# A change to a kernel

A Trainium2 kernel in raw Bass. Each change is traced through the code before it is run; then its result is given, and at the end why.

## The inputs

From the reference program:

~~~python
D_MODEL = 1024
BATCH = 1
SEQ = 512
DEPTH = 2
CHUNK = 64
N_META = 16
Q_BLOCK = 128
DIFF_HEADS = 4
DIFF_HEAD_DIM = 64
DIFF_V_DIM = 2 * DIFF_HEAD_DIM
FOX_HEADS = 8
FOX_HEAD_DIM = 64
DIFF_QK_W = DIFF_HEADS * 2 * DIFF_HEAD_DIM
DIFF_V_W = DIFF_HEADS * DIFF_V_DIM
FOX_W = FOX_HEADS * FOX_HEAD_DIM
EVEN_IN_W = 2 * DIFF_QK_W + DIFF_V_W + 3 * FOX_W + FOX_HEADS
EVEN_MIX_W = DIFF_V_W + FOX_W
RET_HEADS = 4
RET_QK_DIM = D_MODEL // RET_HEADS
RET_V_DIM = 2 * RET_QK_DIM
RET_QK_W = RET_HEADS * RET_QK_DIM
RET_V_W = RET_HEADS * RET_V_DIM
RET_IN_W = 2 * RET_QK_W + 2 * RET_V_W
D_FF = 4 * D_MODEL
N_EVEN = (DEPTH + 1) // 2
N_ODD = DEPTH // 2
DEEPNORM_ALPHA = (2 * DEPTH) ** 0.25
DEEPNORM_BETA = (8 * DEPTH) ** -0.25
LN_EPS = 1e-5
RMS_EPS = 1e-6
F32 = jnp.float32
DEPTH_2 = 1
ATT_HEADS = 16
ATT_HEAD_DIM = 64
KV_LATENT = 128
IDX_HEADS = 8
IDX_DIM = 64
TOPK_MAX = 256
REL_BUCKETS = 32
REL_MAX_DIST = 128
SSM_INNER = 2 * D_MODEL
SSM_HEAD_DIM = 64
SSM_GROUPS = 4
def setup_inputs(seed=0):
    out = dict(first_inputs(seed))
    for name, value in second_inputs(seed + 1).items():
        if name != "x":
            out[name + "_2"] = value
    return out
def setup_inputs(seed=0):
    import zlib
    import numpy as np
    out = dict(_drawn_inputs(seed))
    spreads = {}
    factors = {'diff_lambda': 8.0,
     'diff_subln_g': 5.836,
     'kv_norm_2': 5.481,
     'conv_ssm_b_2': 20.222,
     'conv_ffn_b_2': 8.0,
     'd_skip_2': 4.689,
     'ssm_norm_2': 5.379,
     'norm_ffn_2': 3.436}
    for name, (base, spread) in spreads.items():
        noise = np.random.default_rng([zlib.crc32(name.encode()), seed]).standard_normal(out[name].shape)
        drawn = base * np.exp(spread * noise) if base else spread * noise
        out[name] = __import__('jax').numpy.asarray(drawn.astype(out[name].dtype))
    for name, factor in factors.items():
        out[name] = (out[name] * factor).astype(out[name].dtype)
    return out
~~~

## The kernel

This version passes the check below. Parts that the changes do not touch are left out, as marked.

~~~python
import math
from contextlib import ExitStack
import concourse.bass as bass
import numpy as np
from concourse import mybir
ALU = mybir.AluOpType
ACT = mybir.ActivationFunctionType
F32 = mybir.dt.float32
F32R = mybir.dt.float32r
P = 128
D = 1024
KT = D // P
META = 16
SEQ = 512
T = META + SEQ
HALF = T // 2
QT = SEQ // P
NEG = -1.0e30
FILL = -3.0e38
FIRST_MIN = 3.0e38
ALPHA = 4.0 ** 0.25
LN_EPS = 1e-5
RMS_EPS = 1e-6
LAM_INIT = 0.8 - 0.6 * math.exp(-0.3 * 0)
DIFF_HEADS, FOX_HEADS, RET_HEADS = 4, 8, 4
ATT_HEADS, IDX_HEADS = 16, 8
SSM_GROUPS, HEADS_PER_GROUP = 4, 8
FFN2 = 2816 // P
SKEW = 641 * P
RING = 4
AHEAD = RING - 1
# ... lines 32 to 43 left out
FIRST_CHUNK, FIRST_TILE = {}, {}
_c = _t = 0
for _n, _k in STAGES:
    FIRST_CHUNK[_n], FIRST_TILE[_n] = _c, _t
    _c += _k
# ... lines 49 to 61 stand in the diff
class Step:
    def __init__(self, start, i=0, stride=0):
        self.start, self.i, self.stride = start, i, stride
    def plus(self, k):
        return Step(self.start + k, self.i, self.stride)
    def over(self, n):
        assert self.stride % n == 0
        return Step(self.start // n, self.i, self.stride // n)
    def mod(self, n):
        assert self.stride % n == 0
        return self.start % n
    def at(self, factor=1, plus=0):
        fixed = self.start * factor + plus
        return fixed + self.i * (self.stride * factor) if self.stride else fixed
def loop(eng, n, unroll, body, peel=0, tail=0, chains=()):
# ... lines 77 to 81 left out
        before = [chain.count for chain, _ in chains]
# ... lines 83 to 87 left out
        for (chain, per_step), first in zip(chains, before):
# ... lines 89 to 93 left out
def wait(eng, sem, value):
    if not isinstance(value, int) or value > 0:
        eng.wait_ge(sem, value)
class Chain:
    def __init__(self, sem):
        self.sem, self.count, self.turn = sem, 0, 0
    def mark(self, ins):
        ins.then_inc(self.sem, 1)
        self.count += 1
    def settle(self, eng):
        eng.wait_ge(self.sem, self.turn + self.count)
# ... lines 105 to 113 left out
def program(nc, x_in, weights, params, tables, lam_in, w_uk, w_uv, rel, line, skewed, cum_dram, acum_dram, merged_dram, kept_dram, gate_dram, out):
    with ExitStack() as ctx:
        def sb(name, shape, dt=F32):
            return ctx.enter_context(nc.sbuf_tensor(name, shape, dt))
        def sem(name):
            return ctx.enter_context(nc.semaphore(name))
# ... lines 120 to 123 left out
        x_hi = sb("x_hi", [P, KT, T], F32R)
        x_lo = sb("x_lo", [P, KT, T], F32R)
        ident = sb("ident", [P, P])
# ... lines 127 to 131 left out
        par = sb("par", [P, PARAMS])
        small = sb("small", [P, 64])
        shared = nc.sbuf_base
        placed = {}
        def at(name, shape, dt=F32, start=None):
            off = placed["next"] if start is None else start
            off = (off + 31) // 32 * 32
            size = int(np.prod(shape[1:])) * 4
            assert off + size <= nc.sbuf_usable_end, (name, off + size, nc.sbuf_usable_end)
            placed["next"] = off + size
            return nc.alloc_sbuf_tensor_at(name, shape, dt, offset=off)
        ps = ctx.enter_context(nc.psum_tensor("ps", [P, 8, 512], F32))
        flat = ps[:, :, :].rearrange("p b n -> p (b n)")
        def bank(b, n=1024, rows=slice(0, P)):
            return flat[rows, b * 512:b * 512 + n]
# ... lines 147 to 149 left out
        chunk_done = sem("chunk_done")
        evicted = [sem(f"evicted{s}") for s in range(2)]
        dve_own, act_own = sem("dve_own"), sem("act_own")
        dve_chain, act_chain = Chain(dve_own), Chain(act_own)
        loaded = sem("loaded")
        x_landed = [sem(f"x_landed{n}") for n in range(4)]
        def tiles_out(eng, tile):
            for s in range(2):
                wait(eng, evicted[s], (tile - s + 1) // 2)
        def stream_weights(sp):
            def body(g):
# ... lines 161 to 164 left out
                src = weights[one(g), :, :].rearrange("g p n -> p (g n)")
                sp.dma_start(raw[:, s, :, :].rearrange("p k n -> p (k n)"), src).then_inc(landed[s], 16)
            loop(sp, TOTAL_CHUNKS, RING, body, peel=1)
        def split_hi(act, g):
            if not g.stride and g.start >= TOTAL_CHUNKS:
                return
            s = g.mod(RING)
            act.wait_ge(landed[s], g.over(RING).at(16, 16))
            wait(act, chunk_done, g.at(plus=1 - RING))
            nc.scalar.activation(w_hi[:, s], raw[:, s], ACT.Copy).then_inc(hi_ready, 1)
        def split_lo(dve, g):
            if not g.stride and g.start >= TOTAL_CHUNKS:
                return
            s = g.mod(RING)
            dve.wait_ge(hi_ready, g.at(plus=1))
            nc.vector.tensor_tensor(w_lo[:, s], raw[:, s], w_hi[:, s], ALU.subtract).then_inc(lo_ready, 1)
        def tile_out(tile, wide):
            s = tile.mod(2)
            return ps[:, 2 * s:2 * s + 2, 0:HALF] if wide else ps[:, 2 * s:2 * s + 1, 0:SEQ]
        def halves(ap, wide):
            return ap[:, 0:T].rearrange("p (h n) -> p h n", h=2) if wide else ap[:, META:T].rearrange("p (h n) -> p h n", h=1)
        def chunk_products(pe, name, t, act_hi, act_lo, wide, nk=8, k0=0, start=True, stop=True, ready=None, ks=None):
            kg = KGROUPS.get(name, 1)
            g = t.plus(FIRST_CHUNK[name])
            tile = t.over(kg).plus(FIRST_TILE[name])
            s = g.mod(RING)
            ks = ks or range(nk)
            pe.wait_ge(lo_ready, g.at(plus=1))
            if start and ks[0] == 0:
                wait(pe, evicted[tile.mod(2)], tile.over(2).at())
            o = tile_out(tile, wide)
            parts = [(h, slice(h * HALF, (h + 1) * HALF)) for h in range(2)] if wide else [(0, slice(META, T))]
            for k in ks:
                if ready:
                    pe.wait_ge(ready[0], ready[1] + k0 + k + 1)
                for n, (w, a) in enumerate(((w_hi, act_hi), (w_hi, act_lo), (w_lo, act_hi))):
                    for h, cols in parts:
                        last = nc.tensor.matmul(o[:, h, :], w[:, s, k], a[:, k0 + k, cols],
                                                start=start and k == 0 and n == 0, stop=stop and k == nk - 1 and n == 2)
            if ks[-1] == nk - 1:
                last.then_inc(chunk_done, 1)
# ... lines 206 to 213 left out
        def side_stage(eng, split, name, evict, chains=(), peel=0, unroll=4, tail=0):
# ... lines 215 to 272 left out
        for i, at_step in enumerate(dense_step):
# ... lines 274 to 770 left out
        def inverse_root(act, parts, out, done, eps=RMS_EPS):
            e = 12 if eps == LN_EPS else 13
            for o, i in parts:
                ins = nc.scalar.activation(o, i, ACT.Ln, bias=small[:, e:e + 1])
            act_chain.mark(ins)
            act_chain.settle(act)
            nc.scalar.activation(out, out, ACT.Exp, scale=-0.5).then_inc(done, 1)
        class Norm:
# ... lines 779 to 822 left out
            def dve(self, dve):
# ... lines 824 to 831 left out
                for k in range(KT + 2):
                    if k < KT:
                        o, i = self.xc[:, k, self.c0:T], xc[:, k, self.c0:T]
                        if self.b is not None:
                            ins = nc.vector.tensor_tensor(o, i, self.rt[:, self.c0:T], ALU.mult)
                        else:
                            ins = nc.vector.scalar_tensor_tensor(o, i, par[:, self.g + k:self.g + k + 1], self.rt[:, self.c0:T],
# ... lines 839 to 991 left out
        def ret_act(act, h):
            name = f"ret{h}"
            for c in range(12):
# ... lines 995 to 1000 left out
                src = tile_out(u, wide)
# ... lines 1002 to 1032 left out
        def ret_dve(dve, h):
# ... lines 1034 to 1057 left out
            for e in range(4):
                dve.wait_ge(ret_weighed, 4 * h + e + 1)
                if e == 0:
                    wait(dve, ret_hi_s, 4 * h)
                    wait(dve, ret_lo_s, 4 * h)
                nc.vector.tensor_copy(ro[:, e], bank(6 + e % 2, SEQ)).then_inc(ret_copied, 1)
        def ret_gate_dve(dve, h):
# ... lines 1065 to 1068 left out
            for e in range(4):
                nc.vector.tensor_tensor(ro[:, e], ro[:, e], rg[:, e], ALU.mult).then_inc(ret_gated, 1)
        def ret_lo_dve(dve, h):
            for e in range(4):
                dve.wait_ge(ret_hi_s, 4 * h + e + 1)
                nc.vector.tensor_tensor(ret_lo[:, 4 * (h % 2) + e, META:T], ro[:, e], ret_hi[:, 4 * (h % 2) + e, META:T],
                                        ALU.subtract).then_inc(ret_lo_s, 1)
# ... lines 1076 to 1102 left out
        ln10 = Norm("ln10", FIRST_TILE["up1a"], False, PARAM["ln_g"] + 16, PARAM["ln_b"] + 16)
        mlp1 = Mlp(1, False)
        ln11 = Norm("ln11", FIRST_TILE["latq"], False, PARAM["ln_g"] + 24, PARAM["ln_b"] + 24, last=True)
        rms_mix = Norm("rms_mix", FIRST_TILE["latq"], False, PARAM["norm_mix"], eps=RMS_EPS)
# ... lines 1107 to 1131 stand in the diff
        key_rt = at("key_rt", [P, SEQ])
        iq = at("iq", [P, 4, SEQ])
# ... lines 1134 to 1155 stand in the diff
            a = P * i * (i + 1) // 2
            return slice(a, a + P * (i + 1))
# ... lines 1158 to 1180 stand in the diff
        def keep_tiles(act, name, dst, func=ACT.Copy, scale=1.0, rows=P, n=None):
            def keep(tile, done):
                act.wait_ge(chunk_done, done)
                u = tile.plus(FIRST_TILE[name])
                o = dst[0:rows, one(tile), 0:SEQ] if len(dst.shape) == 3 else dst[0:rows, :].rearrange("p (a n) -> p a n", a=1)
                nc.scalar.activation(o, tile_out(u, False)[0:rows], func, scale=scale).then_inc(evicted[u.mod(2)], 1)
            side_stage(act, split_hi, name, keep)
# ... lines 1188 to 1203 stand in the diff
        def kept_split(eng, n, split):
            split(eng, Step(KEPT_CHUNK + n + AHEAD))
        def kept_act(act, n):
# ... lines 1207 to 1213 stand in the diff
            pe_stage(pe, "latq", x_hi, x_lo, False, ready=rms_mix.ready)
            pe_stage(pe, "latc", x_hi, x_lo, False)
# ... lines 1216 to 1221 stand in the diff
            pe.wait_ge(key_squared, 1)
# ... lines 1223 to 1272 stand in the diff
                kept_split(act, n, split_hi)
                kept_act(act, n)
# ... lines 1275 to 1285 stand in the diff
            for n in range(3 * IDX_HEADS):
# ... lines 1287 to 1293 stand in the diff
                else:
                    dve.wait_ge(idx_added, n)
                    nc.vector.scalar_tensor_tensor(s, r, w, s, ALU.mult, ALU.add).then_inc(idx_added, 1)
                if h == IDX_HEADS - 1:
# ... lines 1298 to 1305 stand in the diff
                    dve_chain.mark(nc.vector.max(top[:, i - 1], select[:, sel_cols(i)]))
                dve_chain.settle(dve)
                for i in range(1, QT):
# ... lines 1309 to 1456 stand in the diff
        def att_merge_dve(dve):
            def gated(tile, done):
                dve.wait_ge(chunk_done, done)
# ... lines 1460 to 1477 left out
        for bufs, n, shape in ((xs, "xs1", [P, 4, SEQ]), (b_row, "b_row1", [P, SEQ]), (c_row, "c_row1", [P, SEQ])):
# ... lines 1479 to 1501 left out
        (dt_a, acum_ready, acum_out, ssm_loaded, dt_turned, dt_kept, conv_done, conv_silu, ssm_turned, seg_args, dec_args,
         seg_exp, dec_exp, abc_exp, y_ready, end_ready, y_done, abc_used, z_ready, u_done, u_sq, ssm_var, ssm_root,
         u_norm, u_hi_s, u_lo_s, zeroed, m_sum, m_hi_s, m_lo_s) = (
            sem(n) for n in ("dt_a", "acum_ready", "acum_out", "ssm_loaded", "dt_turned", "dt_kept", "conv_done", "conv_silu",
# ... lines 1506 to 1511 left out
        def ssm_loads(pool):
# ... lines 1513 to 1520 left out
            for n in range(SSM_GROUPS * CH):
# ... lines 1522 to 1524 left out
                src = bass.AP(tensor=acum_dram.tensor, offset=8 * g * SEQ + c * P, ap=[[0, P], [SEQ, 8], [1, P]])
# ... lines 1526 to 1544 left out
        def dt_act(act):
# ... lines 1546 to 1549 left out
            act_chain.mark(nc.scalar.activation(dt_row[:, 0:1], tile_out(u, False)[0:32], ACT.Identity,
                                                bias=par[0:32, PARAM["dt_bias"]:PARAM["dt_bias"] + 1]))
# ... lines 1552 to 1740 left out
        def convolve(dve, dst, taps, col, src, bias, done, begun=False):
# ... lines 1742 to 2063 left out
    def cols(m, c0, n, rows=(0, 1024)):
# ... lines 2065 to 2082 left out
        for half in range(2):
# ... lines 2084 to 2131 left out
def pack_params(w):
# ... lines 2133 to 2145 left out
    put("conv_ssm_b", w["conv_ssm_b_2"].reshape(24, P))
    put("ssm_norm", w["ssm_norm_2"].reshape(16, P))
    put("d_skip", np.repeat(w["d_skip_2"][0], 64).reshape(16, P))
    put("dt_bias", w["dt_bias_2"])
# ... lines 2150 to 2156 stand in the diff
    def put(name, a):
        out[:a.shape[0], TABLE[name]:TABLE[name] + a.shape[1]] = a
    r, m = np.arange(P)[:, None], np.arange(P)[None]
# ... lines 2160 to 2177 left out
def kernel(**inputs):
# ... lines 2179 to 2182 left out
    arrays = {
        "x_by_feature": np.ascontiguousarray(tokens.T.reshape(KT, P, T).transpose(1, 0, 2)),
        "weights": pack(w),
# ... lines 2186 to 2192 stand in the diff
    nc = _bacc.Bacc("TRN2", target_bir_lowering=False, num_devices=1)
    args = [nc.dram_tensor(f"in_{k}", a.shape, F32, kind="ExternalInput").ap() for k, a in arrays.items()]
    line = nc.dram_tensor("bias_line", (ATT_HEADS, 640), F32, kind="Internal").ap()
    skewed = nc.dram_tensor("bias_skewed", (ATT_HEADS, SKEW), F32, kind="Internal").ap()
# ... lines 2197 to 2200 left out
    kept = nc.dram_tensor("streamed_kept", (len(KEPT), P, SEQ), F32, kind="Internal").ap()
# ... lines 2202 to 2205 left out
~~~

## The check

Each version is built for the chip and then run in the instruction-level simulator with its race detector on. The run must end, and the outputs must be finite and agree with the reference within bounds. A version can fail by a data race, a semaphore race, a deadlock, NaN or inf, wrong values, a read of memory that it has not written, or a refusal by the build. The simulator fills memory that was never written with NaN and refuses most reads of bytes that still belong to an earlier tile. The race detector takes semaphore waits and drains, with what follows from them, as order. Queue order serves between TensorE's matmuls and transposes, except in the row-tile case below; on another engine it does not order a compute instruction's write after an earlier compute instruction's read, whatever the distance. It also counts as data races, when nothing orders them, two engines on one PSUM bank and 32-partition quadrant, reads included; two matmuls from different row tiles of one tiling mode into one bank and quadrant; and two Pool instructions in which different Q7 cores both read or both write the same 16 partitions, the cores being counted from each operand's start partition. A wait on an engine's compute instruction covers its earlier compute instructions. Most reads of SBUF or PSUM bytes last written under another tensor's name are refused, padding included.

## Change 1, to the kernel above

~~~diff
--- before.py
+++ after.py
@@ -49,13 +49,12 @@
     _t += 2 * _k if _n.startswith(("so", "eo")) else _k // KGROUPS.get(_n, 1)
 TOTAL_CHUNKS, TOTAL_TILES = _c, _t
 KEPT = [(n, t) for n in ("z1", "z2", "gate_ssm_a") for t in range(4)]
-KEPT_EARLY = 3
+KEPT_EARLY = 9
 PARAM = {}
 _c = 0
 for _n, _k in [("ln_g", 32), ("ln_b", 32), ("subln_g", 1), ("f_bias", 1), ("norm_mix", 8), ("norm_ffn", 8),
                ("norm_final", 8), ("kv_norm", 1), ("conv_ssm_w", 96), ("conv_ssm_b", 24), ("ssm_norm", 16),
-               ("d_skip", 16), ("dt_bias", 1), ("a_log", 1), ("conv_ffn_w", 132), ("conv_ffn_b", 44),
-               ("rel_far", 16)]:
+               ("d_skip", 16), ("dt_bias", 1), ("a_log", 1), ("conv_ffn_w", 132), ("conv_ffn_b", 44)]:
     PARAM[_n] = _c
     _c += _k
 PARAMS = _c
@@ -1107,25 +1106,26 @@
         placed["next"] = shared
         merged = at("merged", [P, KT, SEQ])
         after_merged = placed["next"]
-        lq = nc.alloc_sbuf_tensor_at("lq", [P, KT, SEQ], F32, offset=shared)
+        kv = nc.alloc_sbuf_tensor_at("kv", [P, 3, 2, SEQ], F32, offset=shared)
+        bias_near = nc.alloc_sbuf_tensor_at("bias_near", [P, 4, 2 * P], F32, offset=shared + 3 * 2 * SEQ * 4)
+        i_relu = nc.alloc_sbuf_tensor_at("i_relu", [P, 4, SEQ], F32, offset=shared)
         key_row = at("key_row", [P, SEQ])
-        key_tok = at("key_tok", [P, QT, P])
         wuk = at("wuk", [P, 8, P])
         wuv = at("wuv", [P, 8, P])
         select = at("select", [P, 1280])
+        dsa_causal = at("dsa_causal", [P, P])
+        att_start = placed["next"]
         att_hi = at("att_hi", [P, KT, T], F32R)
+        lq = nc.alloc_sbuf_tensor_at("lq", [P, KT, T], F32, offset=att_start)
+        gate_start = placed["next"]
         att_lo = at("att_lo", [P, KT, T], F32R)
         kept = at("kept", [P, 2, SEQ])
         dsa_work = placed["next"]
-        bias_near = at("bias_near", [P, 2, 2 * P])
-        q_lat = at("q_lat", [P, 2, SEQ])
-        d_buf = at("d_buf", [P, 4, SEQ])
-        d_norm = at("d_norm", [P, 4, SEQ])
-        d_turn = at("d_turn", [P, 2, SEQ])
-        att_lat = at("att_lat", [P, 2, SEQ])
+        combo = at("combo", [P, 2, 1280])
+        d_buf = at("d_buf", [P, 3, 2, SEQ])
+        d_turn = at("d_turn", [P, 2, 2, SEQ])
         d_stat = at("d_stat", [P, 3, 64])
-        dsa_causal = at("dsa_causal", [P, P])
-        gate_made = nc.alloc_sbuf_tensor_at("gate_made", [P, KT, SEQ], F32, offset=dsa_work - 4 * (2 * SEQ + KT * T))
+        gate_made = nc.alloc_sbuf_tensor_at("gate_made", [P, KT, SEQ], F32, offset=gate_start)
         gate = nc.alloc_sbuf_tensor_at("gate", [P, KT, SEQ], F32, offset=dsa_work)
         key_raw = at("key_raw", [P, SEQ], start=dsa_work)
         key_sq = at("key_sq", [P, SEQ])
@@ -1134,22 +1134,22 @@
         ik = at("ik", [P, SEQ])
         iw_row = at("iw_row", [IDX_HEADS, SEQ])
         iw = at("iw", [P, QT, IDX_HEADS])
-        i_relu = at("i_relu", [P, 2, SEQ])
         top = at("top", [P, 3, 8])
         bucket = at("bucket", [32, 640])
         rel_sb = at("rel_sb", [32, ATT_HEADS])
         line_sb = at("line_sb", [ATT_HEADS, 640])
-        (dsa_loaded, line_done, line_kept, line_out, key_squared, key_mean, key_root, key_ready,
-         key_turned, idx_turned, idx_kept, idx_scored, idx_relu, idx_added, selected) = (
-            sem(n) for n in ("dsa_loaded", "line_done", "line_kept", "line_out", "key_squared", "key_mean",
-                             "key_root", "key_ready", "key_turned", "idx_turned", "idx_kept", "idx_scored", "idx_relu",
+        line_rel = at("line_rel", [ATT_HEADS, 640])
+        (dsa_loaded, line_done, line_copied, line_kept, line_out, key_squared, key_mean, key_root, key_ready,
+         idx_turned, idx_kept, idx_scored, idx_relu, idx_added, selected) = (
+            sem(n) for n in ("dsa_loaded", "line_done", "line_copied", "line_kept", "line_out", "key_squared", "key_mean",
+                             "key_root", "key_ready", "idx_turned", "idx_kept", "idx_scored", "idx_relu",
                              "idx_added", "selected"))
-        (ql_done, ql_kept, d_scored, d_biased, d_expd, d_normed, d_turned, d_kept, d_weighed, lat_kept, att_done, att_hi_s,
+        (kv_done, kv_kept, combo_ready, d_scored, d_biased, d_expd, d_normed, d_turned, d_kept, d_weighed, att_hi_s,
          att_lo_s) = (
-            sem(n) for n in ("ql_done", "ql_kept", "d_scored", "d_biased", "d_expd", "d_normed", "d_turned", "d_kept",
-                             "d_weighed", "lat_kept", "att_done", "att_hi_s", "att_lo_s"))
+            sem(n) for n in ("kv_done", "kv_kept", "combo_ready", "d_scored", "d_biased", "d_expd", "d_normed", "d_turned",
+                             "d_kept", "d_weighed", "att_hi_s", "att_lo_s"))
         skew_out = sem("skew_out")
-        near_in = [sem(f"near_in{n}") for n in range(2)]
+        near_in = [sem(f"near_in{n}") for n in range(4)]
         gate_out, gate_in = sem("gate_out"), sem("gate_in")
         kept_out = [sem(f"kept_out{n}") for n in range(2)]
         def sel_cols(i):
@@ -1158,23 +1158,44 @@
         def dsa_loads(pool):
             pool.wait_ge(norm_lo, rms_mix.lo_at)
             for dst, src in ((bucket[:], tables[0:32, TABLE["bucket"]:TABLE["bucket"] + 640]), (rel_sb[:], rel),
-                             (wuk[:], w_uk), (wuv[:].rearrange("p a n -> p (a n)"), w_uv),
+                             (wuk[:].rearrange("p a n -> p (a n)"), w_uk), (wuv[:].rearrange("p a n -> p (a n)"), w_uv),
                              (dsa_causal[:], tables[:, TABLE["causal"]:TABLE["causal"] + P])):
                 pool.dma_start(dst, src).then_inc(dsa_loaded, 16)
             pool.wait_ge(line_kept, 1)
-            pool.dma_start(line, line_sb[:]).then_inc(line_out, 16)
+            pool.dma_start(line, line_rel[:]).then_inc(line_out, 16)
             pool.wait_ge(line_out, 16)
             for h in range(ATT_HEADS):
                 src = bass.AP(tensor=line.tensor, offset=h * 640 + 256, ap=[[0, P], [1, 384]])
                 dst = bass.AP(tensor=skewed.tensor, offset=h * SKEW + 256, ap=[[641, P], [1, 384]])
                 pool.dma_start(dst, src).then_inc(skew_out, 16)
             pool.wait_ge(skew_out, 16 * ATT_HEADS)
+            def near_load(h):
+                if h >= 4:
+                    pool.wait_ge(combo_ready, 8 * (h // 2 - 1))
+                src = bass.AP(tensor=skewed.tensor, offset=h * SKEW + 383, ap=[[640, P], [1, 2 * P]])
+                pool.dma_start(bias_near[:, h % 4], src).then_inc(near_in[h % 4], 16)
+            for h in range(4):
+                near_load(h)
             pool.wait_ge(selected, 1)
-            for h in range(ATT_HEADS):
-                if h >= 2:
-                    pool.wait_ge(d_biased, 4 * (h - 1))
-                src = bass.AP(tensor=skewed.tensor, offset=h * SKEW + 383, ap=[[640, P], [1, 2 * P]])
-                pool.dma_start(bias_near[:, h % 2], src).then_inc(near_in[h % 2], 16)
+            for half in range(2):
+                for i in (2, 3):
+                    far = slice(sel_cols(i).start, sel_cols(i).stop - 2 * P)
+                    nc.gpsimd.tensor_copy(combo[:, half, far], select[:, far])
+            for k in range(ATT_HEADS // 2):
+                for i in range(QT):
+                    for half in range(2):
+                        h, p = 2 * k + half, 2 * (QT * k + i) + half
+                        stop = sel_cols(i).stop
+                        near = slice(stop - min(2, i + 1) * P, stop)
+                        if i == 0:
+                            pool.wait_ge(near_in[h % 4], 16 * (h // 4 + 1))
+                        if k:
+                            pool.wait_ge(d_biased, p - 7)
+                        nc.gpsimd.tensor_tensor(combo[:, half, near], select[:, near],
+                                                bias_near[:, h % 4, 2 * P - (near.stop - near.start):2 * P], ALU.add).then_inc(combo_ready, 1)
+                for h in (2 * k + 4, 2 * k + 5):
+                    if h < ATT_HEADS:
+                        near_load(h)
             pool.wait_ge(att_lo_s, KT)
             pool.wait_ge(gate_out, 16)
             pool.dma_start(gate[:].rearrange("p k n -> p (k n)"), gate_dram).then_inc(gate_in, 16)
@@ -1188,16 +1209,22 @@
         def tile_kept(eng, name, n=1):
             tiles_out(eng, FIRST_TILE[name] + n)
         KEPT_CHUNK, KEPT_TILE = FIRST_CHUNK[KEPT[0][0]], FIRST_TILE[KEPT[0][0]]
-        ND = ATT_HEADS * QT
+        ND = ATT_HEADS // 2 * QT
         later = len(KEPT) - KEPT_EARLY
-        fill_step = {(KEPT_EARLY + n, k): 1 + (8 * n + k) * (ND - 2) // (8 * later) for n in range(later) for k in range(KT)}
+        FILLS = 3
+        fill_at = {(KEPT_EARLY + n, k): FILLS + (8 * n + k) * FILLS * (ND - 2) // (8 * later) for n in range(later) for k in range(KT)}
+        fill_step = {piece: slot // FILLS for piece, slot in fill_at.items()}
+        def kept_out_at(n):
+            return ps[:, 6:7, 0:SEQ] if n >= KEPT_EARLY else tile_out(Step(KEPT_TILE + n), False)
         def kept_pe(pe, n, k):
             ck, u = KEPT_CHUNK + n, KEPT_TILE + n
             if k == 0:
                 pe.wait_ge(lo_ready, ck + 1)
                 pe.wait_ge(evicted[u % 2], u // 2)
+                if n >= KEPT_EARLY:
+                    tiles_out(pe, u)
             for i, (w, a) in enumerate(((w_hi, x_hi), (w_hi, x_lo), (w_lo, x_hi))):
-                last = nc.tensor.matmul(ps[:, 2 * (u % 2), 0:SEQ], w[:, ck % RING, k], a[:, k, META:T],
+                last = nc.tensor.matmul(kept_out_at(n)[:, 0, :], w[:, ck % RING, k], a[:, k, META:T],
                                         start=k == 0 and i == 0, stop=k == KT - 1 and i == 2)
             if k == KT - 1:
                 last.then_inc(chunk_done, 1)
@@ -1207,7 +1234,7 @@
             u = KEPT_TILE + n
             act.wait_ge(chunk_done, KEPT_CHUNK + n + 1)
             wait(act, kept_out[n % 2], 16 * (n // 2))
-            nc.scalar.activation(kept[:, n % 2:n % 2 + 1], tile_out(Step(u), False), ACT.Copy).then_inc(evicted[u % 2], 1)
+            nc.scalar.activation(kept[:, n % 2:n % 2 + 1], kept_out_at(n), ACT.Copy).then_inc(evicted[u % 2], 1)
             act.wait_ge(evicted[u % 2], u // 2 + 1)
             act.dma_start(kept_dram[n], kept[:, n % 2]).then_inc(kept_out[n % 2], 16)
         def select_pe(pe):
@@ -1216,6 +1243,10 @@
             pe_stage(pe, "idxq", x_hi, x_lo, False)
             pe_stage(pe, "idxk", x_hi, x_lo, False)
             pe_stage(pe, "idxw", x_hi, x_lo, False)
+            def gate_pieces(first, stop):
+                for r in range(first, stop):
+                    chunk_products(pe, "gate_att", Step(r // KT), x_hi, x_lo, False, ks=[r % KT])
+            gate_pieces(0, GATE_LEAD)
             pe.wait_ge(dsa_loaded, 5 * 16)
             nc.tensor.matmul(flat[0:ATT_HEADS, 3072:3584], rel_sb[:], bucket[:, 0:512], start=True, stop=True)
             nc.tensor.matmul(flat[0:ATT_HEADS, 3584:3712], rel_sb[:], bucket[:, 512:640], start=True, stop=True).then_inc(line_done, 1)
@@ -1223,50 +1254,71 @@
             nc.tensor.matmul(bank(4, SEQ), ones_h[:], key_sq[:], start=True, stop=True).then_inc(key_mean, 1)
             tiles_out(pe, FIRST_TILE["gate_att"])
             for j in range(QT):
-                last = nc.tensor.transpose(flat[:, 1024 + 8 * j:1024 + 8 * j + 8], iw_row[:, j * P:(j + 1) * P], ident[0:8, 0:8])
+                last = nc.tensor.transpose(flat[:, 2560 + 8 * j:2560 + 8 * j + 8], iw_row[:, j * P:(j + 1) * P], ident[0:8, 0:8])
             last.then_inc(idx_turned, 1)
-            for n in range(3 * IDX_HEADS):
-                i, h = 1 + n // IDX_HEADS, n % IDX_HEADS
-                rows = slice(64 * (h % 2), 64 * (h % 2) + 64)
-                if n < 2:
-                    pe.wait_ge(idx_kept, 1)
-                else:
-                    pe.wait_ge(idx_relu, n - 1)
-                nc.tensor.matmul(bank(2 + n % 2, P * (i + 1)), iq[rows, h // 2, i * P:(i + 1) * P], ik[rows, 0:P * (i + 1)],
-                                 start=True, stop=True).then_inc(idx_scored, 1)
-            pe.wait_ge(key_ready, 1)
-            for j in range(QT):
-                last = nc.tensor.transpose(flat[:, 2560 + j * P:2560 + (j + 1) * P], key_row[:, j * P:(j + 1) * P], ident[:])
-            last.then_inc(key_turned, 1)
-            pe.wait_ge(idx_relu, 3 * IDX_HEADS)
-            for t in range(KT):
+            for m in range(IDX_PAIRS):
+                i, q = 1 + m // 4, m % 4
+                if m == 1:
+                    pe.wait_ge(line_copied, 1)
+                if m >= 2:
+                    pe.wait_ge(idx_relu, 2 * (m - 1))
+                for half in range(2):
+                    rows = slice(64 * half, 64 * half + 64)
+                    nc.tensor.matmul(bank(idx_bank(2 * m + half), P * (i + 1)), iq[rows, q, i * P:(i + 1) * P], ik[rows, 0:P * (i + 1)],
+                                     start=True, stop=True).then_inc(idx_scored, 1)
+                gate_pieces(gate_before(m), gate_before(m + 1))
+            for t in range(GATE_MIXED, KT):
                 chunk_products(pe, "gate_att", Step(t), x_hi, x_lo, False)
+                if t == KT - 2:
+                    pe.wait_ge(key_ready, 1)
+                    pe.wait_ge(idx_relu, 2 * IDX_PAIRS)
+                    d_kv(pe, 0)
             for n in range(KEPT_EARLY):
                 for k in range(KT):
                     kept_pe(pe, n, k)
+        IDX_PAIRS = 3 * IDX_HEADS // 2
+        GATE_LEAD, GATE_MIXED = 4, 3
+        def gate_before(m):
+            return GATE_LEAD + (GATE_MIXED * KT - GATE_LEAD) * m // IDX_PAIRS
+        def gate_done_by(t):
+            return min(m for m in range(IDX_PAIRS + 1) if gate_before(m) >= KT * (t + 1))
+        def idx_bank(n):
+            return (1, 3, 6, 7)[n % 4]
+        def gate_keep(act, t):
+            u = FIRST_TILE["gate_att"] + t
+            act.wait_ge(chunk_done, FIRST_CHUNK["gate_att"] + t + 1)
+            nc.scalar.activation(gate_made[:, t:t + 1], tile_out(Step(u), False), ACT.Sigmoid).then_inc(evicted[u % 2], 1)
+        def gate_split(eng, t, split):
+            split(eng, Step(FIRST_CHUNK["gate_att"] + t + AHEAD))
         def select_act(act):
-            keep_tiles(act, "latq", lq, scale=0.125)
+            keep_tiles(act, "latq", lq[:, :, META:T], scale=0.125)
             keep_tiles(act, "latc", key_raw)
             keep_tiles(act, "idxq", iq)
             keep_tiles(act, "idxk", ik)
             keep_tiles(act, "idxw", iw_row, rows=IDX_HEADS)
             tile_kept(act, "latc")
             nc.scalar.activation(key_sq[:], key_raw[:], ACT.Square).then_inc(key_squared, 1)
+            gate_split(act, 0, split_hi)
             act.wait_ge(line_done, 1)
-            nc.scalar.activation(line_sb[:], flat[0:ATT_HEADS, 3072:3712], ACT.Copy).then_inc(line_kept, 1)
-            act.wait_ge(key_mean, 1)
-            inverse_root(act, [(key_rt[:], bank(4, SEQ))], key_rt[:], key_root)
-            for n in range(3 * IDX_HEADS):
-                i = 1 + n // IDX_HEADS
-                act.wait_ge(idx_scored, n + 1)
-                if n >= 2:
-                    act.wait_ge(idx_added, n - 1)
-                nc.scalar.activation(i_relu[:, n % 2, 0:P * (i + 1)], bank(2 + n % 2, P * (i + 1)), ACT.Relu).then_inc(idx_relu, 1)
-            for t in range(KT):
-                u = FIRST_TILE["gate_att"] + t
-                split_hi(act, Step(FIRST_CHUNK["gate_att"] + t + AHEAD))
-                act.wait_ge(chunk_done, FIRST_CHUNK["gate_att"] + t + 1)
-                nc.scalar.activation(gate_made[:, t:t + 1], tile_out(Step(u), False), ACT.Sigmoid).then_inc(evicted[u % 2], 1)
+            nc.scalar.activation(line_sb[:], flat[0:ATT_HEADS, 3072:3712], ACT.Copy).then_inc(line_copied, 1)
+            for m in range(IDX_PAIRS):
+                i = 1 + m // 4
+                for n in (2 * m, 2 * m + 1):
+                    act.wait_ge(idx_scored, n + 1)
+                    if n >= 4:
+                        act.wait_ge(idx_added, n - 3)
+                    nc.scalar.activation(i_relu[:, n % 4, 0:P * (i + 1)], bank(idx_bank(n), P * (i + 1)), ACT.Relu).then_inc(idx_relu, 1)
+                for t in range(GATE_MIXED - 1):
+                    if gate_done_by(t) == m + 1:
+                        gate_keep(act, t)
+                        gate_split(act, t + 1, split_hi)
+            for t in range(GATE_MIXED - 1, KT):
+                gate_keep(act, t)
+                if t + 1 < KT:
+                    gate_split(act, t + 1, split_hi)
+                if t == GATE_MIXED:
+                    act.wait_ge(key_mean, 1)
+                    inverse_root(act, [(key_rt[:], bank(4, SEQ))], key_rt[:], key_root)
             tiles_out(act, FIRST_TILE["gate_att"] + KT)
             act.dma_start(gate_dram, gate_made[:].rearrange("p k n -> p (k n)")).then_inc(gate_out, 16)
             for n in range(KEPT_EARLY):
@@ -1275,11 +1327,11 @@
         def select_dve(dve):
             for name in ("latq", "latc", "idxq", "idxk", "idxw"):
                 only_split(dve, split_lo, name)
-            dve.wait_ge(key_root, 1)
-            g = par[:, PARAM["kv_norm"]:PARAM["kv_norm"] + 1]
-            nc.vector.scalar_tensor_tensor(key_row[:], key_raw[:], g, key_rt[:], ALU.mult, ALU.mult).then_inc(key_ready, 1)
+            gate_split(dve, 0, split_lo)
+            dve.wait_ge(line_copied, 1)
+            nc.vector.tensor_scalar(line_rel[:], line_sb[:], line_sb[:, 0:1], None, ALU.subtract).then_inc(line_kept, 1)
             dve.wait_ge(idx_turned, 1)
-            nc.vector.tensor_copy(iw[:].rearrange("p a n -> p (a n)"), flat[:, 1024:1056]).then_inc(idx_kept, 1)
+            nc.vector.tensor_copy(iw[:].rearrange("p a n -> p (a n)"), flat[:, 2560:2592]).then_inc(idx_kept, 1)
             dve.wait_ge(idx_kept, 1)
             dve.wait_ge(dsa_loaded, 5 * 16)
             nc.vector.tensor_copy(select[:, 0:P], dsa_causal[:])
@@ -1287,7 +1339,7 @@
                 i, h = 1 + n // IDX_HEADS, n % IDX_HEADS
                 w = iw[:, i, h:h + 1]
                 s = select[:, sel_cols(i)]
-                r = i_relu[:, n % 2, 0:P * (i + 1)]
+                r = i_relu[:, n % 4, 0:P * (i + 1)]
                 dve.wait_ge(idx_relu, n + 1)
                 if h == 0:
                     nc.vector.tensor_scalar(s, r, w, None, ALU.mult).then_inc(idx_added, 1)
@@ -1298,8 +1350,12 @@
                     dve.wait_ge(idx_added, n + 1)
                     d = select[:, sel_cols(i).stop - P:sel_cols(i).stop]
                     dve_chain.mark(nc.vector.tensor_tensor(d, d, dsa_causal[:], ALU.add))
-            split_after = {1: 0, 2: 1, 4: 2, 5: 3, 7: 4, 8: 5, 9: 6, 11: 7, 12: 8, 13: 9, 14: 10}
-            assert len(split_after) == KT + KEPT_EARLY
+                for t in range(GATE_MIXED - 1):
+                    if 2 * gate_done_by(t) == n + 1:
+                        gate_split(dve, t + 1, split_lo)
+            splits = KT + KEPT_EARLY - GATE_MIXED
+            split_after = {1 + 15 * q // splits: GATE_MIXED + q for q in range(splits)}
+            assert len(split_after) == splits
             for turn in range(16):
                 dve_chain.settle(dve)
                 for i in range(1, QT):
@@ -1309,148 +1365,153 @@
                     s = select[:, sel_cols(i)]
                     dve_chain.mark(nc.vector.match_replace(s, top[:, i - 1], s, FILL))
                 if turn in split_after:
-                    split_lo(dve, Step(FIRST_CHUNK["gate_att"] + split_after[turn] + AHEAD))
+                    gate_split(dve, split_after[turn], split_lo)
+                if turn == 3:
+                    dve.wait_ge(key_root, 1)
+                    g = par[:, PARAM["kv_norm"]:PARAM["kv_norm"] + 1]
+                    nc.vector.scalar_tensor_tensor(key_row[:], key_raw[:], g, key_rt[:], ALU.mult, ALU.mult).then_inc(key_ready, 1)
+                if turn == 9:
+                    d_kv_keep(dve, 0)
             dve_chain.settle(dve)
             s = select[:, P:1280]
             dve_chain.mark(nc.vector.tensor_scalar(s, s, FILL, 1.0, ALU.is_equal, ALU.subtract))
             dve_chain.settle(dve)
-            dve_chain.mark(nc.vector.tensor_scalar(s, s, -NEG, None, ALU.mult))
+            nc.vector.tensor_scalar(s, s, -NEG, None, ALU.mult).then_inc(selected, 1)
+        def kv_banks(k):
+            return 6 if k == 0 else 2 * (k % 2)
+        def d_kv(pe, k):
+            b0 = kv_banks(k)
+            if k:
+                pe.wait_ge(d_biased, 2 * QT * (k - 1))
+            nc.tensor.matmul(bank(b0, SEQ), wuk[:, k, :], key_row[:], start=True, stop=True)
+            for b in range(QT):
+                last = nc.tensor.matmul(flat[:, (b0 + 1) * 512 + b * P:(b0 + 1) * 512 + (b + 1) * P], key_row[:, b * P:(b + 1) * P], wuv[:, k, :],
+                                        start=True, stop=True)
+            last.then_inc(kv_done, 1)
+        def d_kv_keep(dve, k):
+            dve.wait_ge(kv_done, k + 1)
+            if k >= 3:
+                dve.wait_ge(d_weighed, QT * (k - 2))
+            nc.vector.tensor_copy(kv[:, k % 3], ps[:, kv_banks(k):kv_banks(k) + 2, :]).then_inc(kv_kept, 1)
+        def score_at(s, half):
+            k, i = divmod(s, QT)
+            b = 2 * (k % 2) if i != 2 else 2 - 2 * (k % 2)
+            o = (b + half) * 512 + (P if i == 1 else 0)
+            return flat[:, o:o + P * (i + 1)]
+        def d_scores(pe, s):
+            k, i = divmod(s, QT)
+            if i == 0:
+                pe.wait_ge(kv_kept, k + 1)
+            if i == 2 and k + 1 < ATT_HEADS // 2:
+                pe.wait_ge(kv_kept, k + 2)
+            if s >= 2:
+                pe.wait_ge(d_biased, 2 * (s - 1))
+            for half in range(2):
+                rows = slice(64 * half, 64 * half + 64)
+                nc.tensor.matmul(score_at(s, half), lq[rows, k, META + i * P:META + (i + 1) * P], kv[rows, k % 3, 0, 0:P * (i + 1)],
+                                 start=True, stop=True).then_inc(d_scored, 1)
+        def d_bias(dve, s):
+            i = s % QT
+            w = P * (i + 1)
+            if s >= 3:
+                dve.wait_ge(d_turned, s - 2)
+            for half in range(2):
+                p = 2 * s + half
+                dve.wait_ge(d_scored, p + 1)
+                dve.wait_ge(combo_ready, p + 1)
+                nc.vector.tensor_tensor_reduce(d_buf[:, s % 3, half, 0:w], score_at(s, half), combo[:, half, sel_cols(i)], -1.0, FIRST_MIN,
+                                               ALU.add, ALU.min, d_stat[:, 0, p:p + 1]).then_inc(d_biased, 1)
+        def d_exp(act, s):
+            w = P * (s % QT + 1)
+            for half in range(2):
+                p = 2 * s + half
+                e = d_buf[:, s % 3, half, 0:w]
+                act.wait_ge(d_biased, p + 1)
+                nc.scalar.activation(e, e, ACT.Exp, scale=-1.0, bias=d_stat[:, 0, p:p + 1], accum_out=d_stat[:, 1, p:p + 1]).then_inc(d_expd, 1)
+        def d_divide(dve, s):
+            w = P * (s % QT + 1)
+            dve.wait_ge(d_expd, 2 * s + 2)
+            dve_chain.mark(nc.vector.reciprocal(d_stat[:, 2, 2 * s:2 * s + 2], d_stat[:, 1, 2 * s:2 * s + 2]))
             dve_chain.settle(dve)
-            dve.wait_ge(key_turned, 1)
-            nc.vector.tensor_copy(key_tok[:].rearrange("p a n -> p (a n)"), bank(5, SEQ)).then_inc(selected, 1)
-        def d_query(pe, h):
-            rows = slice(64 * (h % 2), 64 * (h % 2) + 64)
-            wait(pe, ql_kept, h)
-            nc.tensor.matmul(bank(3, SEQ), wuk[rows, h // 2, :], lq[rows, h // 2, :], start=True, stop=True).then_inc(ql_done, 1)
-        def d_scores(pe, p):
-            h, i = divmod(p, QT)
+            for half in range(2):
+                e = d_buf[:, s % 3, half, 0:w]
+                last = nc.vector.tensor_scalar(e, e, d_stat[:, 2, 2 * s + half:2 * s + half + 1], None, ALU.mult)
+            last.then_inc(d_normed, 1)
+        def d_turn_pe(pe, s):
+            pe.wait_ge(d_normed, s + 1)
+            wait(pe, d_kept, s)
+            for half in range(2):
+                for b in range(s % QT + 1):
+                    o = (4 + half) * 512 + b * P
+                    last = nc.tensor.transpose(flat[:, o:o + P], d_buf[:, s % 3, half, b * P:(b + 1) * P], ident[:])
+            last.then_inc(d_turned, 1)
+        def d_keep(act, s):
+            w = P * (s % QT + 1)
+            act.wait_ge(d_turned, s + 1)
+            if s >= 2:
+                act.wait_ge(d_weighed, s - 1)
+            nc.scalar.activation(d_turn[:, s % 2, :, 0:w], ps[:, 4:6, 0:w], ACT.Copy).then_inc(d_kept, 1)
+        def d_values(pe, s):
+            k, i = divmod(s, QT)
+            pe.wait_ge(d_kept, s + 1)
             if i == 0:
-                pe.wait_ge(ql_kept, h + 1)
-            if p >= 2:
-                pe.wait_ge(d_biased, p - 1)
-            nc.tensor.matmul(bank(4 + p % 2, P * (i + 1)), q_lat[:, h % 2, i * P:(i + 1) * P], key_row[:, 0:P * (i + 1)],
-                             start=True, stop=True).then_inc(d_scored, 1)
-        def d_bias(dve, p):
-            h, i = divmod(p, QT)
-            w = P * (i + 1)
-            near = min(w, 2 * P)
-            s = d_buf[:, p % 4]
-            dve.wait_ge(d_scored, p + 1)
-            dve.wait_ge(near_in[h % 2], 16 * (h // 2 + 1))
-            if p >= 4:
-                dve.wait_ge(d_normed, p - 3)
-            dve_chain.mark(nc.vector.tensor_tensor(s[:, w - near:w], bank(4 + p % 2, w)[:, w - near:w], bias_near[:, h % 2, 2 * P - near:2 * P], ALU.add))
-            if w > near:
-                far = par[:, PARAM["rel_far"] + h:PARAM["rel_far"] + h + 1]
-                dve_chain.mark(nc.vector.tensor_scalar(s[:, 0:w - near], bank(4 + p % 2, w - near), far, None, ALU.add))
-            dve_chain.settle(dve)
-            nc.vector.tensor_tensor_reduce(s[:, 0:w], s[:, 0:w], select[:, sel_cols(i)], -1.0, FIRST_MIN, ALU.add, ALU.min,
-                                           d_stat[:, 0, p:p + 1]).then_inc(d_biased, 1)
-        def d_exp(act, p):
-            w = P * (p % QT + 1)
-            s = d_buf[:, p % 4, 0:w]
-            act.wait_ge(d_biased, p + 1)
-            nc.scalar.activation(s, s, ACT.Exp, scale=-1.0, bias=d_stat[:, 0, p:p + 1], accum_out=d_stat[:, 1, p:p + 1]).then_inc(d_expd, 1)
-        def d_divide(dve, p):
-            w = P * (p % QT + 1)
-            dve.wait_ge(d_expd, p + 1)
-            dve_chain.mark(nc.vector.reciprocal(d_stat[:, 2, p:p + 1], d_stat[:, 1, p:p + 1]))
-            if p >= 4:
-                dve.wait_ge(d_turned, p - 3)
-            dve_chain.settle(dve)
-            nc.vector.tensor_scalar(d_norm[:, p % 4, 0:w], d_buf[:, p % 4, 0:w], d_stat[:, 2, p:p + 1], None, ALU.mult).then_inc(d_normed, 1)
-        def d_turn_pe(pe, p):
-            pe.wait_ge(d_normed, p + 1)
-            if p:
-                pe.wait_ge(d_kept, p)
-            for b in range(p % QT + 1):
-                last = nc.tensor.transpose(flat[:, 3072 + b * P:3072 + (b + 1) * P], d_norm[:, p % 4, b * P:(b + 1) * P], ident[:])
-            last.then_inc(d_turned, 1)
-        def d_keep(act, p):
-            w = P * (p % QT + 1)
-            act.wait_ge(d_turned, p + 1)
-            if p >= 2:
-                act.wait_ge(d_weighed, p - 1)
-            nc.scalar.activation(d_turn[:, p % 2, 0:w], bank(6, w), ACT.Copy).then_inc(d_kept, 1)
-        def d_values(pe, p):
-            h, i = divmod(p, QT)
-            pe.wait_ge(d_kept, p + 1)
-            if i == 0:
-                wait(pe, lat_kept, h)
+                wait(pe, att_lo_s, k)
             for b in range(i + 1):
-                last = nc.tensor.matmul(flat[:, 3584 + i * P:3584 + (i + 1) * P], key_tok[:, b, :], d_turn[:, p % 2, b * P:(b + 1) * P],
-                                        start=b == 0, stop=b == i)
+                for half in range(2):
+                    rows = slice(64 * half, 64 * half + 64)
+                    v = b * P + 64 * half
+                    last = nc.tensor.matmul(flat[rows, 3584 + i * P:3584 + (i + 1) * P], kv[:, k % 3, 1, v:v + 64],
+                                            d_turn[:, s % 2, half, b * P:(b + 1) * P], start=b == 0, stop=b == i)
             last.then_inc(d_weighed, 1)
-        def d_out(pe, h):
-            rows = slice(64 * (h % 2), 64 * (h % 2) + 64)
-            pe.wait_ge(lat_kept, h + 1)
-            if h % 2 == 0:
-                wait(pe, att_lo_s, h // 2)
-            nc.tensor.matmul(bank(1, SEQ, rows), wuv[:, h // 2, 64 * (h % 2):64 * (h % 2) + 64], att_lat[:, h % 2],
-                             start=True, stop=True).then_inc(att_done, 1)
         def sparse_pe(pe):
-            pe.wait_ge(selected, 1)
-            d_query(pe, 0)
-            d_query(pe, 1)
-            for s in range(ND + 6):
+            def fill(s, part):
+                for (n, k), slot in fill_at.items():
+                    if slot == FILLS * s + part:
+                        kept_pe(pe, n, k)
+            tiles_out(pe, KEPT_TILE + KEPT_EARLY)
+            for s in range(ND + 3):
                 if s < ND:
                     d_scores(pe, s)
-                if s % QT == 2 and 2 <= s // QT + 2 < ATT_HEADS and s < ND:
-                    d_query(pe, s // QT + 2)
-                for (n, k), at_step in fill_step.items():
-                    if at_step == s:
-                        kept_pe(pe, n, k)
-                if 4 <= s < ND + 4:
-                    d_turn_pe(pe, s - 4)
-                if 5 <= s < ND + 5:
-                    d_values(pe, s - 5)
-                if s >= 6 and (s - 6) % QT == QT - 1:
-                    d_out(pe, (s - 6) // QT)
+                    if s % QT == 1 and s // QT + 1 < ATT_HEADS // 2:
+                        d_kv(pe, s // QT + 1)
+                fill(s, 0)
+                if 3 <= s:
+                    d_values(pe, s - 3)
+                fill(s, 1)
+                if 2 <= s < ND + 2:
+                    d_turn_pe(pe, s - 2)
+                fill(s, 2)
         def sparse_act(act):
-            act.wait_ge(selected, 1)
-            def query(h):
-                act.wait_ge(ql_done, h + 1)
-                if h >= 2:
-                    act.wait_ge(d_scored, QT * (h - 1))
-                nc.scalar.activation(q_lat[:, h % 2], bank(3, SEQ), ACT.Copy).then_inc(ql_kept, 1)
-            query(0)
-            query(1)
-            for s in range(ND + 7):
-                if s >= 6 and (s - 6) % QT == QT - 1 and s - 6 < ND:
-                    h = (s - 6) // QT
-                    act.wait_ge(d_weighed, QT * (h + 1))
-                    if h >= 2:
-                        act.wait_ge(att_done, h - 1)
-                    nc.scalar.activation(att_lat[:, h % 2], bank(7, SEQ), ACT.Copy).then_inc(lat_kept, 1)
-                if s >= 7 and (s - 7) % (2 * QT) == 2 * QT - 1:
-                    k = (s - 7) // (2 * QT)
-                    act.wait_ge(att_done, 2 * k + 2)
-                    nc.scalar.activation(att_hi[:, k, META:T], bank(1, SEQ), ACT.Copy).then_inc(att_hi_s, 1)
-                if 5 <= s < ND + 5:
-                    d_keep(act, s - 5)
+            for s in range(ND + 3):
                 if s < ND:
                     d_exp(act, s)
-                if s % QT == 3 and s // QT + 2 < ATT_HEADS:
-                    query(s // QT + 2)
+                if 2 <= s < ND + 2:
+                    d_keep(act, s - 2)
+                if s >= 3 and (s - 3) % QT == QT - 1:
+                    k = (s - 3) // QT
+                    act.wait_ge(d_weighed, QT * (k + 1))
+                    nc.scalar.activation(att_hi[:, k, META:T], bank(7, SEQ), ACT.Copy).then_inc(att_hi_s, 1)
                 for n in range(KEPT_EARLY, len(KEPT)):
-                    if fill_step[n, 0] + 1 == s:
+                    if fill_step[n, 0] == s:
                         kept_split(act, n, split_hi)
                     if fill_step[n, KT - 1] + 1 == s:
                         kept_act(act, n)
         def sparse_dve(dve):
-            for s in range(ND + 8):
-                if s >= 8 and (s - 8) % (2 * QT) == 2 * QT - 1:
-                    k = (s - 8) // (2 * QT)
+            for s in range(ND + 4):
+                if s < ND:
+                    d_bias(dve, s)
+                if s >= 4 and (s - 4) % QT == QT - 1:
+                    k = (s - 4) // QT
                     if k == 0:
                         dve.wait_ge(gate_out, 16)
                     dve.wait_ge(att_hi_s, k + 1)
-                    nc.vector.tensor_tensor(att_lo[:, k, META:T], bank(1, SEQ), att_hi[:, k, META:T], ALU.subtract).then_inc(att_lo_s, 1)
-                if s < ND:
-                    d_bias(dve, s)
+                    nc.vector.tensor_tensor(att_lo[:, k, META:T], bank(7, SEQ), att_hi[:, k, META:T], ALU.subtract).then_inc(att_lo_s, 1)
                 if 1 <= s < ND + 1:
                     d_divide(dve, s - 1)
+                if s < ND and s % QT == 1 and s // QT + 1 < ATT_HEADS // 2:
+                    d_kv_keep(dve, s // QT + 1)
                 for n in range(KEPT_EARLY, len(KEPT)):
-                    if fill_step[n, 0] + 1 == s:
+                    if fill_step[n, 0] == s:
                         kept_split(dve, n, split_lo)
         def att_merge_pe(pe):
             pe_stage(pe, "att_out", att_hi, att_lo, False, ready=(att_lo_s, 0))
@@ -2150,7 +2211,6 @@
     put("a_log", w["a_log_2"])
     put("conv_ffn_w", w["conv_ffn_w_2"][0].reshape(132, P))
     put("conv_ffn_b", w["conv_ffn_b_2"].reshape(44, P))
-    out[:, PARAM["rel_far"]:PARAM["rel_far"] + 16] = w["rel_bias_2"][31][None]
     return out
 def shape_tables():
     out = np.zeros((P, TABLES), np.float32)
@@ -2186,7 +2246,7 @@
         "params": pack_params(w),
         "tables": shape_tables(),
         "lam": np.ascontiguousarray(np.broadcast_to(w["diff_lambda"].reshape(1, 256), (P, 256))),
-        "w_uk": np.ascontiguousarray(w["w_uk_2"][0].reshape(8, P, P).transpose(1, 0, 2)),
+        "w_uk": np.ascontiguousarray(w["w_uk_2"][0].transpose(2, 0, 1).reshape(P, 1024)),
         "w_uv": np.ascontiguousarray(w["w_uv_2"][0].transpose(2, 0, 1).reshape(P, 1024)),
         "rel": np.ascontiguousarray(w["rel_bias_2"]),
     }
~~~

### Trace

1. The hunks, in order.
- `KEPT_EARLY` goes from 3 to 9; `rel_far` is dropped, also in `pack_params`.
- SBUF: `kv`, `i_relu` and `bias_near` lie over `merged`; `lq` aliases `att_hi`; `combo`, `d_buf` and `d_turn` sit at `dsa_work`; `line_rel` is new.
- Semaphores: new `line_copied`, `kv_done`, `kv_kept`, `combo_ready`, four `near_in`.
- `dsa_loads`: Pool builds `combo` from `select` and `bias_near`.
- Fill schedule: late kept tiles go to bank 6.
- `select_pe/act/dve`: gate pieces are interleaved; index banks are 1, 3, 6, 7; `iw` transposes go to bank 5.
- Sparse stage: head pairs; `d_kv` and scores in banks 0 to 3 (pair 0's `d_kv` in 6, 7), transposes in 4, 5, values in 7.
- Host: `w_uk` becomes latent-major.

2. Space and aliases. The work area is 10240 + 12288 + 8192 + 768 = 31488 bytes against 32000 before; `key_tok` (2048) leaves and `dsa_causal` (512) moves ahead, so the total shrinks. `kv` covers bytes 0 to 12288 of `shared`, `i_relu` 0 to 8192, `bias_near` 12288 to 16384. Does `d_kv_keep(dve, 0)` overwrite `i_relu` under a reader? DVE passes `dve.wait_ge(idx_added, n + 1)` at n = 23 before turn 9, so no. `combo` lies over `key_raw`, `key_sq`, `key_rt` and half of `iq`; Pool writes it after `pool.wait_ge(selected, 1)`, which follows `key_root`, the `key_row` product and `idx_relu` 24. `att_hi[:, k]` replaces `lq[:, k]` only after `d_weighed` reaches 4(k+1), later on PE than pair k's scores.

3. Pool. Far ranges are 384:512 and 768:1024; near ranges are 0:128, 128:384, 512:768, 1024:1280, so all 1280 columns are written. All operands are SBUF from partition 0. The rewrite at p = 8 waits `d_biased` 1, the read by p = 0; at p = 63 it waits 56, the read by p = 55. `near_load(4)` waits `combo_ready` 8, all of pair 0; `near_load(15)` waits 48, through pair 5, which held slots 2 and 3. Each slot has one DMA in flight. The far copies carry no increment but precede the first `combo_ready` increment, which covers them.

4. Select-phase banks. Gate tiles use 0 and 2, `key_mean` 4, `iw` 5. Pair m = 0 writes banks 1 and 3; m = 1 writes 6 and 7 after `line_copied`; m = 2 waits `idx_relu` 2, and m = 11 waits 20, which frees banks 6 and 7 from n = 18, 19. The two row halves always land in different banks. The removed `idx_kept` wait guarded bank 2, which no longer holds the transposes. `d_kv(pe, 0)` waits `idx_relu` 24 before banks 6 and 7. No conflict here.

5. Is there a cycle in the weight splits? Let F be the first gate chunk. `gate_before` gives 4, 5, 7, 9, 10, 12, 14, 15, 17, 19, 20, 22, 24, so `gate_done_by` is 3 and 8. ACT keeps tile 0 after m = 2, and PE issues piece 7 right after m = 2; tile 1 is kept after m = 7, with piece 15 issued there. ACT splits F+3 to F+10, then F+11+n, which is contiguous if `KEPT_CHUNK` is F+8, as the old table of KT + `KEPT_EARLY` splits implies; `STAGES` is left out. `split_after` maps turns 1 to 14 to splits 3 to 16, fourteen keys. Turn 3 waits `key_root`, which ACT raises after gate tile 3, needing only lo F+3. Turn 9 waits `kv_done` 1, issued after tile 6, needing lo F+6 (turn 1) and `key_ready` (turn 3). Every wait is met by earlier work.

6. Values. The near read takes line index 383 + c − r, so 511 is distance 0 and column 0 is distance 511; subtracting `line_sb[:, 0:1]` removes a per-head constant, which softmax ignores, provided column 0 holds bucket 31. The `bucket` table is left out. `wuk[:, k, :]` as lhsT gives keys by feature, and `key_row` blocks against `wuv[:, k, :]` give values by token. The shapes agree.

7. Late fills. Slots run 3 to 29, 33 to 59, 63 to 89, that is steps 1 to 9, 11 to 19, 21 to 29. Bank 6 is free after `kv_kept` 1, waited at s = 0; `kept_act(9)` runs at s = 10, and `tiles_out(pe, u)` holds the next tile. This closes.

8. Score banks. `score_at` gives, for k = 0: s = 0 banks 0, 1, columns 0:128; s = 1 banks 0, 1, columns 128:384; s = 2 banks 2, 3; s = 3 banks 0, 1. `d_scores` waits `d_biased` 2(s−1), which covers steps up to s−2 only, so neighbouring steps need different banks. Steps 1 to 2, 2 to 3 and 3 to 4 change banks. Steps 0 and 1 share them.
PE at s = 1: i = 1 skips both `kv_kept` waits and `if s >= 2` is false. Between the two score pairs no fill has slot 0 to 2, and `d_values` and `d_turn_pe` have not begun, so the matmul into bank 0 follows with no wait. DVE's `d_bias(0)`, half 0, waits `d_scored` 1 and `combo_ready` 1, then reads bank 0, columns 0:128, on all partitions. `d_scored` 1 is the first matmul of s = 0, and `combo_ready` derives from `selected` and `near_in`, not from PE's s = 1. Neither access precedes the other. The Trainium skill, page "PSUM — Partial Sum Buffer", states that a different address in the same bank and quadrant still collides, and the check counts two engines on one bank and quadrant as a data race.
Middle trip, s = 5: it waits `d_biased` 8 (steps 0 to 3); the preceding `d_turn_pe(2)` waits `d_normed` 3, raised before `d_bias(4)`; step 4's reads of banks 2 and 3 stay unordered. Last pair, s = 29: it waits 56 while step 28 reads banks 2 and 3. The conflict recurs for every pair.

9. Remaining places. `d_kv(pe, k+1)` waits `d_biased` 8k, which frees the banks of step 4k−1, and i = 2 waits `kv_kept` k+2. `d_buf` reuse waits `d_turned` s−2; banks 4 and 5 wait `d_kept` s; `d_turn` waits `d_weighed` s−1. `d_values` writes partitions 0:64 and 64:128 of bank 7 as separate groups in separate quadrants, after `att_lo_s` k. `d_stat` columns end at 63. These are ordered.

10. Weighing. No build refusal, cycle or foreign read shows before the sparse stage. The one fault is the missing order between PE's score matmuls at s = 1 and DVE's reduce at s = 0 on banks 0 and 1; it is present on every schedule, since no wait links them. The forecast is a data race, a PSUM bank conflict at the first head pair.

Verdict before the run: it fails with a data race (chance of passing: 6 in 100).

### Result

The version failed with a data race.

~~~text
PsumBankConflict: PSUM bank conflict (core 0): DVE READ(ps) and the earlier PE WRITE(ps) both use PSUM bank 0, partitions 0-31, and nothing orders them: the earlier instruction is PE instruction #9904 and engine DVE is only synchronized with PE instructions through #9902.
Prior Instruction I-9073 :  PE Matmult out=[dt.float32@ps_set+128:[[4096, 128], [1, 256]]] in=[dt.float32@kv_103_set:[[3072, 64], [1, 256]], dt.float32@lq_112_set+144:[[4224, 64], [1, 128]]] start_tensor_calc=True stop_tensor_calc=True tile_size=(64, 128) tile_position=(0, 0)  update:S[d_scored]++1
Current Instruction I-19248 : DVE TENSOR_TENSOR_REDUCE_ADD_MIN wait:S[combo_ready]>=1 out=[dt.float32@d_buf_116_set:[[3072, 128], [1, 128]], dt.float32@d_stat_118_set:[[192, 128], [1, 1]]] in=[dt.float32@ps_set:[[4096, 128], [1, 128]], dt.float32@combo_115_set:[[2560, 128], [1, 128]], 300000000000000000000000000000000000000, -1] isa_opcode=174 verify=True op_name=TENSOR_TENSOR_REDUCE_ADD_MIN rd1_en=True subdim=0 shape=CustomDveShape.TTSS imm2=0.0 row=2 perf_max=0 stateful=False 
~~~

## Trying a fix

Step 8 found this fault: PE #9904 is the first matmul of s = 1, writing bank 0 from column 128, while DVE's reduce of s = 0 knows only #9902. Every i = 1 step needs `d_biased` at 2 * s before that write.

~~~diff
--- before.py
+++ after.py
@@ -1405,5 +1405,7 @@
             if i == 2 and k + 1 < ATT_HEADS // 2:
                 pe.wait_ge(kv_kept, k + 2)
-            if s >= 2:
+            if i == 1:
+                pe.wait_ge(d_biased, 2 * s)
+            elif s >= 2:
                 pe.wait_ge(d_biased, 2 * (s - 1))
             for half in range(2):
~~~

At i = 1 both reduces of step s - 1 precede the matmuls into their banks; other neighbouring steps change banks. No cycle appears: at s = 5, `d_bias(4)` needs `d_turned` 2, raised in PE step 3, and `combo_ready` 10, whose Pool waits reach only `d_biased` 2. Space and bank use stay unchanged. Values and later stages remain the risk, since the race ended the run early, but the printed waits there close. Chance of passing: 77 in 100.

The patched version passed the check.

The pass confirms the wait and that no second fault lay behind it under this check, in this one run; the patched version was not run on a chip. The patch cures the fault at the i = 1 step of all eight pairs. It gives up the overlap of those matmuls with the reduces of step s - 1. Half 0 waits for slightly more than bank order needs: `d_biased` 2 * s - 1 would free its bank.

## Why change 1 failed

The check's rule decides the case: two engines on one PSUM bank and 32-partition quadrant need an order between them, whichever columns they use. The two-step lag is older than the change: the earlier `d_scores`, with one head a step, waited for `d_biased` p - 1, and was protected by alternating `bank(4 + p % 2, ...)`.

The Trainium skill, page "PSUM — Partial Sum Buffer", agrees: disjoint columns still collide, raising status 1004 and corrupting reads. A run on a chip would be at risk whenever the two overlap in time (inferred, not run).

The trace in hindsight. Step 8 decided it. The repeats at s = 5 and s = 29 (waits 8 and 56) recount correctly, but the failing run stopped at the first pair. The new wait covers them too, with `d_biased` 10 and 58.

The trace named no second fault, and the patched version, which changes that one wait, passed.

Step 5 assumed `KEPT_CHUNK` is F+8 with `STAGES` left out, and step 6 assumed column 0 of the left-out `bucket` table holds bucket 31. The patched version leaves the split schedule and `line_rel` untouched, so its pass supports both assumptions without proving them.

To carry over. When a change reassigns PSUM banks in a software pipeline, list the bank of every step and check each reuse against what the writer's wait covers: a wait that lags two steps needs neighbouring steps in different banks or in different quadrants. A column offset inside one bank and quadrant does not separate two engines.
